# Second-level Strassen for the m6 products, with right-hand forms streamed from DRAM and reworked slot, bank and operand placement

A Trainium2 kernel in Tile, reviewed for correctness before it was run.

## The reference

~~~python
import numpy as np
def setup_inputs():
    m, k, n = 4096, 4096, 4096
    return {
        "a": np.random.randn(m, k).astype(np.float32),
        "b": np.random.randn(k, n).astype(np.float32),
        "bias": np.random.randn(n).astype(np.float32),
    }
def reference(a: np.ndarray, b: np.ndarray, bias: np.ndarray) -> np.ndarray:
    return np.tanh(np.matmul(a, b) + bias)
import numpy as _np_drawn
_drawn = setup_inputs
def setup_inputs():
    _np_drawn.random.seed(43460892)
    return _drawn()
~~~

## The kernel before

This version passed the check below.

~~~python
from contextlib import ExitStack
import concourse.bass as bass
import concourse.tile as tile
from concourse import mybir
from concourse._compat import with_exitstack
from concourse.bass import ds
P = 128
QP = 32
NB = 512
NCW = 2 * NB
T = 16
TB = 4
TP = T // 2
PLAIN = 3
WARM = 8
fp32 = mybir.dt.float32
fp16 = mybir.dt.float16
bf16 = mybir.dt.bfloat16
ADD = mybir.AluOpType.add
SUB = mybir.AluOpType.subtract
MUL = mybir.AluOpType.mult
TANH = mybir.ActivationFunctionType.Tanh
COPY = mybir.ActivationFunctionType.Copy
PRODUCTS = {
    0: ("m2", "s2", "b11"),
    2: ("m5", "s5", "b22"),
    4: ("m3", "a11", "d3"),
    5: ("m1", "s1", "d1"),
    6: ("m4", "a22", "d4"),
    8: ("m6", "s6", "e6"),
    10: ("m7", "s7", "e7"),
}
SLOTS = 7
LEAD = 3
FIRST = {0: 6, 2: 0, 4: 4, 5: 5, 6: 2, 8: 8, 10: 10}
LAST = (ds(0, 384), ds(384, 128))
TWICE = {1: ("m3", "m4"), 2: ("m3", "m4"), 3: ("m3", "m4")}
TWO = {"m3": ("a11", "d3", "c", 0), "m4": ("a22", "d4", "d", 1)}
PLACE = {
    "m3": {"s2": 0, "s5": 1, "s1": 2, "s6": 3, "s7": 0},
    "m4": {"s2": 1, "s5": 2, "s1": 0, "s6": 3, "s7": 1},
}
OVER = {"e6": (0, 1), "e7": (1, 0)}
HALF = (ds(0, NB // 2), ds(NB // 2, NB // 2))
QUADS = ("a11", "a12", "a21", "a22")
ORDER = "ABCCBAABCCBAABCCBAABCCBA"
ROWS = {"A": (0, 1), "B": (2, 3), "C": (4, 5)}
CTILES = (("e7_2", "e6_2"), ("e7_3", "e6_3"))
@with_exitstack
def kernel_body(
    ctx: ExitStack,
    tc: tile.TileContext,
    a: bass.AP,
    b: bass.AP,
    bias: bass.AP,
    out: bass.AP,
):
    nc = tc.nc
    M, K = a.shape
    K2, N = b.shape
    assert (M, K, K2, N) == (4096, 4096, 4096, 4096)
    NC = N // NCW
    NP = M // (2 * P)
    KQ = K // 4
    singles = ctx.enter_context(tc.tile_pool(name="singles", bufs=1))
    bops = ctx.enter_context(tc.tile_pool(name="bops", bufs=1))
    quads = ctx.enter_context(tc.tile_pool(name="quads", bufs=2))
    sums = ctx.enter_context(tc.tile_pool(name="sums", bufs=3))
    wide = ctx.enter_context(tc.tile_pool(name="wide", bufs=8))
    temps = ctx.enter_context(tc.tile_pool(name="temps", bufs=2))
    outs = ctx.enter_context(tc.tile_pool(name="outs", bufs=3))
    psum = ctx.enter_context(tc.tile_pool(name="psum", bufs=1, space=bass.MemoryType.PSUM))
    dram = ctx.enter_context(tc.tile_pool(name="dram", bufs=1, space=bass.MemoryType.DRAM))
    ctx.enter_context(tc.manual_schedule())
    def tt(out_, in0, in1, op):
        nc.vector.tensor_tensor(out=out_, in0=in0, in1=in1, op=op)
    zeros = singles.tile([P, NB], fp16, name="zeros")
    ident = singles.tile([P, P], fp16, name="ident")
    scratch = [dram.tile([P, 4, T, P], fp16, name=f"scratch_{i}") for i in range(NP)]
    def bank(n, s, what):
        two = items[n][2] is not None
        if what == "w":
            return banks[5 + 2 * (n % 2)]
        if what == "z":
            return banks[4 + 2 * (n % 2) + (s if two else 0)]
        return banks[(0 if what == "d" else 2) + (s if two else n % 2)]
    items = []
    for c in range(NC):
        order = list(range(NP)) if c % 2 == 0 else list(range(NP - 1, -1, -1))
        duo = tuple(order[:2])
        if c > 0:
            items += [(c, duo, 0, True), (c, duo, 1, True)]
        items += [(c, (i,), None, False) for i in order[2 if c else PLAIN:-2]]
        duo = tuple(reversed(order[-2:]))
        if c < NC - 1:
            items += [(c, duo, 0, False), (c, duo, 1, False)]
        else:
            items += [(c, (i,), None, False) for i in order[-2:]]
    early = {*range(5, NP)}
    partner, twos = {}, {}
    for c in TWICE:
        alone = [
            n for n, item in enumerate(items)
            if item[0] == c and item[2] is None and (c > 1 or item[1][0] in early)
        ]
        alone = alone[: len(alone) // 2 * 2]
        partner.update(zip(alone[::2], alone[1::2]))
        twos.update({n: [i for i in TWICE[c] if i == "m3" or n > alone[1]] for n in alone})
    second = {v: k for k, v in partner.items()}
    def by_two(n, what):
        return what in twos.get(n, ())
    def again(n):
        return items[n][3]
    def stays(n):
        return n + 2 < len(items) and items[n + 2][3]
    def natural(n):
        c, pairs, part, _ = items[n]
        return not again(n) and (c == 0 or (c == 1 and pairs[0] not in early))
    def kept(n):
        c, pairs, part, _ = items[n]
        return natural(n) and (c == 1 or pairs[0] in early)
    nat, aset = {}, {}
    def load_nat(n, r):
        c, pairs, part, _ = items[n]
        for u in range(2):
            if n < LEAD:
                tl = wide.tile([P, 4, KQ // 2], fp16, name="nat", tag="wide")
                for q in (0, 2, 1, 3):
                    src = a[ds((2 * pairs[0] + r) * P, P), ds(q * KQ + u * KQ // 2, KQ // 2)]
                    nc.gpsimd.dma_start(
                        out=tl[ds(q * QP, QP), :, :],
                        in_=src.rearrange("(mb p) k -> p mb k", p=QP),
                    )
            elif part is None:
                tl = wide.tile([P, 2, KQ], fp16, name="nat", tag="wide")
                for q in (0, 2, 1, 3):
                    src = a[ds((2 * pairs[0] + r) * P + u * 2 * QP, 2 * QP), ds(q * KQ, KQ)]
                    nc.gpsimd.dma_start(
                        out=tl[ds(q * QP, QP), :, :],
                        in_=src.rearrange("(mb p) k -> p mb k", p=QP),
                    )
            else:
                tl = wide.tile([P, 4, KQ // 2], fp16, name="nat", tag="wide")
                for q in (0, 2, 1, 3):
                    src = a[ds((2 * pairs[u] + r) * P, P), ds(q * KQ + part * KQ // 2, KQ // 2)]
                    nc.gpsimd.dma_start(
                        out=tl[ds(q * QP, QP), :, :],
                        in_=src.rearrange("(mb p) k -> p mb k", p=QP),
                    )
            nat[n, r, u] = tl
    def quad(n, name):
        if name not in aset[n]:
            aset[n][name] = quads.tile([P, T, P], fp16, name=name, tag=name)
        return aset[n][name]
    def transpose(dst, src, lowest):
        nb, tb = src.shape[2], src.shape[3] // QP
        split = [(0, nb, "P mb b (t x) -> P mb b t x")]
        if lowest:
            split = [(0, 1, "P mb b (x t) -> P mb b t x"), (1, nb - 1, split[0][2])]
        for b0, n, order in split:
            if n:
                nc.vector.transpose(
                    dst[:, ds(b0 * tb, n * tb), :].rearrange(
                        "P (b t) (mb p) -> P mb b t p", t=tb, p=QP
                    ),
                    src[:, :, ds(b0, n), :].rearrange(order, t=tb),
                )
    def turn(n, name, u):
        c, pairs, part, _ = items[n]
        r, h = int(name[1]) - 1, int(name[2]) - 1
        src = nat[n, r, u].rearrange("P mb (b h k) -> P mb b h k", h=2, k=TB * QP)[:, :, :, h, :]
        if part is None and n >= LEAD:
            dst = quad(n, name)[:, :, ds(u * 2 * QP, 2 * QP)]
        else:
            dst = quad(n, name)[:, ds(u * TP, TP), :]
        transpose(dst, src, h == 0 and not part and not (u and n < LEAD))
    def stored(n, name):
        c, pairs, part, _ = items[n]
        i = QUADS.index(name)
        if part is None:
            return [(quad(n, name), scratch[pairs[0]][:, i, :, :])]
        return [
            (quad(n, name)[:, ds(s * TP, TP), :], scratch[p][:, i, ds(part * TP, TP), :])
            for s, p in enumerate(pairs)
        ]
    def keep(n, name):
        if kept(n):
            for here, there in stored(n, name):
                nc.sync.dma_start(out=there, in_=here)
    def fetch(n, name):
        for here, there in stored(n, name):
            nc.sync.dma_start(out=here, in_=there)
    def asum(n, name, half=None):
        s = aset[n]
        x, y = {
            "s2": ("a21", "a22"), "s5": ("a12", "a11"), "s1": ("a22", "a11"),
            "s6": ("a21", "a11"), "s7": ("a22", "a12"),
        }[name]
        over = {"s6": "a21", "s7": "a12"}.get(name)
        if half == 1:
            pass
        elif over is None or stays(n):
            s[name] = sums.tile([P, T, P], fp16, name=name, tag="sum")
        else:
            s[name] = s[over]
        ts_ = ds(0, T) if half is None else ds(half * TP, TP)
        tt(s[name][:, ts_], s[x][:, ts_], s[y][:, ts_], SUB)
    bop, raw = {}, {}
    side = bops.tile([P, TB, NCW], fp16, name="side", tag="side")
    def new_bop(name, blk):
        if blk == 0 and name in ("b11", "e6"):
            bop[name, blk] = side[:, :, ds(0 if name == "b11" else NB, NB)]
        else:
            bop[name, blk] = bops.tile([P, TB, NB], fp16, name=f"{name}_{blk}", tag=f"{name}_{blk}")
        return bop[name, blk]
    def load_b(dst, c, blk, h, j, nt=TB):
        off = b.offset + (2 * blk + h) * TB * QP * N + c * NCW + j * NB
        dx, dt = (1, QP) if h or blk else (TB, 1)
        for t in range(0, TB, nt):
            for q in (0, 2, 1, 3):
                src = bass.AP(
                    tensor=b.tensor, offset=off + (q * KQ + t * dt) * N,
                    ap=[[dx * N, QP], [dt * N, nt], [1, NB]],
                )
                nc.gpsimd.dma_start(out=dst[ds(q * QP, QP), ds(t, nt)], in_=src)
    def load_raw(name, c, blk):
        raw[name, blk] = wide.tile([P, TB, NB], fp16, name=name, tag="wide")
        nt = TB // 2 if c == 2 and name == "b21" else TB
        load_b(raw[name, blk], c, blk, *((0, 1) if name == "b12" else (1, 0)), nt)
    def load_op(name, c, blk):
        load_b(new_bop(name, blk), c, blk, *((0, 0) if name == "b11" else (1, 1)))
    def bsum(name, blk):
        x, y, op = {
            "d3": ("b12", "b22", ADD), "d1": ("b11", "b22", SUB), "d4": ("b11", "b21", ADD),
            "e6": ("b11", "b12", ADD), "e7": ("b21", "b22", ADD),
        }[name]
        x, y = (bop[i, blk] if (i, blk) in bop else raw[i, blk] for i in (x, y))
        tt(new_bop(name, blk), x, y, op)
    bias_bc = singles.tile([P, NCW], fp32, name="bias_bc")
    def load_bias(c):
        nb = NB if c == NC - 1 else NCW
        for n0 in range(0, NCW, nb):
            src = bias[ds(c * NCW + n0, nb)]
            nc.sync.dma_start(
                out=bias_bc[:, ds(n0, nb)],
                in_=bass.AP(tensor=src.tensor, offset=src.offset, ap=[[0, P], *src.ap]),
            )
    def bias_parts():
        x = bops.tile([2 * QP, 2, NB], fp32, name="x", tag="d1_1")
        parts = bops.tile([2 * QP, 3, NB], bf16, name="parts", tag="d4_1")
        pick = bops.tile([2 * QP, 2, P], bf16, name="pick", tag="e6_1")
        nc.vector.memset(zeros, 0.0)
        nc.vector.memset(ident, 1.0)
        nc.vector.memset(x[:, 0], 0.0)
        nc.sync.dma_start(out=x[::QP, 0], in_=bias[:NCW].rearrange("(j n) -> j n", n=NB))
        nc.vector.memset(pick, 0.0)
        for j in range(2):
            nc.vector.memset(pick[ds(j * QP, 1), j], 1.0)
        return x, parts, pick
    def split_bias(i, x, parts, pick):
        if i == 0:
            nc.vector.tensor_scalar(
                out=parts[:, 0], in0=x[:, 0], scalar1=3e38, scalar2=-3e38,
                op0=mybir.AluOpType.min, op1=mybir.AluOpType.max,
            )
            tt(x[:, 1], x[:, 0], parts[:, 0], SUB)
        else:
            nc.vector.tensor_copy(parts[:, 1], x[:, 1])
            tt(parts[:, 2], x[:, 1], parts[:, 1], SUB)
    def spread_bias(x, parts, pick):
        ps = [psum.tile([P, NB], fp32, name="spread", tag=f"ps_{4 + j}") for j in range(2)]
        for i in range(3):
            for j in range(2):
                nc.tensor.matmul(ps[j], pick[:, j], parts[:, i], start=i == 0, stop=i == 2)
        for j in range(2):
            nc.scalar.copy(bias_bc[:, ds(j * NB, NB)], ps[j])
    state, asides = {}, {}
    def last_product(n, left, right):
        c, (pair,), part, _ = items[n]
        st = state[n, 0]
        for to, half, queue in ((st["v"], LAST[0], nc.sync), (st["w"], LAST[1], nc.scalar)):
            for t in range(T):
                nc.tensor.matmul(
                    to[:, half], aset[n][left][:, t, :], bop[right, t // TB][:, t % TB, half],
                    start=False, stop=t == T - 1, skip_group_check=True,
                )
            o = new_out()
            nc.scalar.activation(o[:, half], to[:, half], TANH)
            queue.dma_start(
                out=out[ds((2 * pair + 1) * P, P), ds(c * NCW + NB + half.start, half.size)],
                in_=o[:, half],
            )
    def product(n, what, left, right):
        c, pairs, part, _ = items[n]
        for s, pair in enumerate(pairs):
            st = state.setdefault((n, s), {})
            where = {"m2": "z", "m5": "z", "m1": "z", "m7": "z", "m3": "c", "m4": "d", "m6": "v"}[what]
            if n < LEAD:
                where = {"m1": "w", "m7": "w"}.get(what, where)
            st[where] = bank(n, s, where)
            ts_ = range(T) if part is None else range(TP)
            for i, t in enumerate(ts_):
                at = aset[n][left][:, t + s * TP, :]
                tb = t if part is None else part * TP + t
                bt = bop[right, tb // TB][:, tb % TB, :]
                nc.tensor.matmul(
                    st[where], at, bt,
                    start=(what == "m2" or n < LEAD and what == "m1") and i == 0, stop=i == len(ts_) - 1,
                    skip_group_check=True,
                )
            if n < LEAD:
                lead_after(n, what, st)
            else:
                after(n, s, what, st)
    def store(o, pair, r, c, j):
        nc.sync.dma_start(
            out=out[ds((2 * pair + r) * P, P), ds(c * NCW + j * NB, NB)], in_=o
        )
    def new_out():
        return outs.tile([P, NB], fp32, name="o", tag="o")
    def result(src, *where):
        o = new_out()
        nc.scalar.activation(o, src, TANH)
        store(o, *where)
    def after(n, s, what, st):
        c, pairs, part, _ = items[n]
        pair = pairs[s]
        first, last = part in (None, 0), part in (None, 1)
        if what == "m2":
            add21 = bias_bc[:, :NB] if first else asides[pair][0]
            add12 = bias_bc[:, NB:] if first else asides[pair][1]
            st["d"] = bank(n, s, "d")
            if by_two(n, "m4"):
                st["ds"] = temps.tile([P, NB], fp32, name="ds", tag="ds")
                tt(st["ds"], st["z"], add21, ADD)
            else:
                tt(st["d"], st["z"], add21, ADD)
            st["s"] = temps.tile([P, NB], fp32, name="s", tag="sc")
            tt(st["s"], st["z"], add12, SUB)
        elif what == "m5":
            st["c"] = bank(n, s, "c")
            if by_two(n, "m3"):
                tt(st["s"], st["z"], st["s"], SUB)
                if n in second:
                    twice_after(n, "m3")
            else:
                tt(st["c"], st["z"], st["s"], SUB)
        elif what == "m3":
            if last:
                st["cs"] = temps.tile([P, NB], fp32, name="cs", tag="sc")
                nc.scalar.copy(st["cs"], st["c"])
                if not first:
                    tt(st["cs"], st["cs"], asides[pair][2], ADD)
                result(st["c"], pair, 0, c, 1)
            else:
                asides[pair] = [
                    tl[:, i]
                    for tl in (wide.tile([P, 2, NB], fp32, name="aside", tag="wide") for _ in range(2))
                    for i in range(2)
                ]
                nc.scalar.copy(asides[pair][1], st["c"])
        elif what == "m1":
            if last:
                st["v"] = bank(n, s, "v")
                if n in partner:
                    twice(n, "m3", 2)
                if n < len(items) - 1:
                    tt(st["v"], st["cs"], st["z"], SUB)
                else:
                    st["w"] = bank(n - 1, s, "z")
                    for to, half in ((st["v"], LAST[0]), (st["w"], LAST[1])):
                        tt(to[:, half], st["cs"][:, half], st["z"][:, half], SUB)
            else:
                st["v"] = bank(n, s, "v")
                nc.scalar.activation(st["v"], st["z"], COPY, scale=-1.0)
        elif what == "m4":
            if last:
                st["ds"] = temps.tile([P, NB], fp32, name="ds", tag="ds")
                nc.scalar.copy(st["ds"], st["d"])
                if not first:
                    tt(st["ds"], st["ds"], asides[pair][3], ADD)
                result(st["d"], pair, 1, c, 0)
            else:
                nc.scalar.copy(asides[pair][0], st["d"])
        elif what == "m6":
            if last:
                result(st["v"], pair, 1, c, 1)
            else:
                nc.scalar.copy(asides[pair][2], st["v"])
        else:
            if last:
                if n in twos and n + 2 < len(items) and not again(n + 2) and not natural(n + 2):
                    fetch(n + 2, "a12")
                o = new_out()
                tt(o, st["ds"], st["z"], SUB)
                nc.scalar.activation(o, o, TANH)
                store(o, pair, 0, c, 0)
            else:
                nc.scalar.activation(asides[pair][3], st["z"], COPY, scale=-1.0)
    lefts, rights, away = [], {}, {}
    def new_right(what, *names):
        for name in names:
            rights[what, name] = wide.tile([P, TP, NB // 2], fp16, name="g", tag="wide")
    def new_lefts():
        lefts[:] = [
            tl[:, ds(i * TP, TP)]
            for tl in (wide.tile([P, T, P], fp16, name="h", tag="wide") for _ in range(2))
            for i in range(2)
        ]
    def quarter(what, r, j, i):
        return bop[TWO[what][1], 2 * r + i][:, :, HALF[j]]
    def twice_right(what, name):
        x, y, op = {
            "d1": ((0, 0), (1, 1), SUB), "d4": ((0, 0), (1, 0), ADD), "d3": ((0, 1), (1, 1), ADD),
            "e6": ((0, 0), (0, 1), ADD), "e7": ((1, 0), (1, 1), ADD),
        }[name]
        over = OVER.get(name)
        for i in range(2):
            if (what, name) in rights:
                to = rights[what, name][:, ds(i * TB, TB)]
            else:
                to = quarter(what, *over, i)
            tt(to, quarter(what, *x, i), quarter(what, *y, i), op)
    def move(what, c, out_):
        for name, (r, j) in OVER.items():
            if out_:
                away[what, c, name] = dram.tile([P, TP, NB // 2], fp16, name=f"away_{what}_{c}_{name}")
            for i in range(2):
                there = away[what, c, name][:, ds(i * TB, TB)]
                here = quarter(what, r, j, i)
                nc.sync.dma_start(*(there, here) if out_ else (here, there))
    def twice_left(n, what, name):
        left = TWO[what][0]
        p, q = ([aset[i][left][:, ds(h * TP, TP)] for h in range(2)] for i in (n, partner[n]))
        x, y = {
            "s2": (q[0], q[1]), "s5": (p[1], p[0]), "s1": (q[1], p[0]),
            "s6": (q[0], p[0]), "s7": (p[1], q[1]),
        }[name]
        tt(lefts[PLACE[what][name]], x, y, SUB)
    def twice_clear(n, what):
        where = TWO[what][2]
        for i, j in ((n, 1), (partner[n], 0)):
            nc.scalar.copy(bank(i, 0, where)[:, HALF[j]], zeros[:, HALF[0]])
    def twice(n, what, group):
        left_, right_, where, wh = TWO[what]
        p, q = bank(n, 0, where), bank(partner[n], 0, where)
        w = banks[5 + 2 * (n % 2)][:, HALF[wh]]
        def one(to, left, right):
            over = OVER.get(right, right)
            for t in range(TP):
                if isinstance(left, str):
                    at = lefts[PLACE[what][left]][:, t]
                else:
                    at = aset[left[0]][left_][:, left[1] * TP + t]
                if (what, right) in rights:
                    bt = rights[what, right][:, t]
                else:
                    bt = quarter(what, *over, t // TB)[:, t % TB]
                nc.tensor.matmul(
                    to, at, bt, start=False, stop=t == TP - 1, skip_group_check=True
                )
        if group == 0:
            one(q[:, HALF[0]], "s2", (0, 0))
            one(p[:, HALF[1]], "s5", (1, 1))
            x = new_out()[:, HALF[0]]
            nc.scalar.copy(x, q[:, HALF[0]])
            tt(w, x, p[:, HALF[1]], ADD)
        elif group == 1:
            one(w, "s1", "d1")
            one(q[:, HALF[0]], (partner[n], 1), "d4")
            one(p[:, HALF[1]], (n, 0), "d3")
            x = new_out()[:, HALF[0]]
            nc.scalar.copy(x, w)
            tt(p[:, HALF[0]], q[:, HALF[0]], x, SUB)
            tt(q[:, HALF[1]], p[:, HALF[1]], x, SUB)
        if group in (2, 3):
            one(p[:, HALF[0]], "s7", "e7")
        if group in (2, 4):
            one(q[:, HALF[1]], "s6", "e6")
        if group in (2, 3):
            twice_after(n, what)
        if group in (2, 4) and what == "m4":
            twice_after(partner[n], what)
    def twice_after(n, what):
        c, (pair,), part, _ = items[n]
        st = state[n, 0]
        if what == "m3":
            st["cs"] = temps.tile([P, NB], fp32, name="cs", tag="sc")
            tt(st["cs"], st["c"], st["s"], ADD)
            result(st["cs"], pair, 0, c, 1)
        else:
            tt(st["ds"], st["ds"], st["d"], ADD)
            result(st["ds"], pair, 1, c, 0)
    def lead_bias(n):
        nc.scalar.copy(bank(n, 0, "d"), bias_bc[:, :NB])
    def set_aside(st):
        st["zs"] = temps.tile([P, NB], fp32, name="zs", tag="sc")
        nc.scalar.copy(st["zs"], st["z"])
    def lead_add(n):
        c, (pair,), part, _ = items[n]
        st = state[n, 0]
        if n == 0:
            set_aside(st)
        tt(st["d"], st["d"], st["zs"], ADD)
        st["ds"] = temps.tile([P, NB], fp32, name="ds", tag="ds")
        nc.scalar.copy(st["ds"], st["d"])
    def lead_after(n, what, st):
        c, (pair,), part, _ = items[n]
        if what == "m2":
            st["c"] = bank(n, 0, "c")
            tt(st["c"], bias_bc[:, NB:], st["z"], SUB)
            if n:
                set_aside(st)
        elif what == "m3":
            st["cs"] = temps.tile([P, NB], fp32, name="cs", tag="sc")
            nc.scalar.copy(st["cs"], st["c"])
            result(st["d"], pair, 1, c, 0)
        elif what == "m1":
            st["v"] = st["c"]
            tt(st["v"], st["cs"], st["w"], SUB)
        elif what == "m5":
            o = new_out()
            tt(o, st["cs"], st["z"], ADD)
            nc.scalar.activation(o, o, TANH)
            store(o, pair, 0, c, 1)
            tt(st["ds"], st["ds"], st["z"], SUB)
        elif what == "m6":
            result(st["v"], pair, 1, c, 1)
        elif what == "m7":
            o = new_out()
            tt(o, st["ds"], st["w"], SUB)
            nc.scalar.activation(o, o, TANH)
            store(o, pair, 0, c, 0)
    work = {}
    def at_slot(slot, f, *args):
        work.setdefault(slot, []).append((f, args))
    def prepare(n):
        s0 = SLOTS * (n - 1)
        part = items[n][2]
        if again(n):
            at_slot(s0, lambda: aset[n].update((i, aset[n - 2][i]) for i in QUADS))
        elif natural(n):
            loads = {0: (-5, -4), 1: (4, 5), 2: (6, 7)}.get(n, (s0 - 7, s0 - 4))
            for r in (1, 0):
                at_slot(loads[1 - r], load_nat, n, r)
                if n == 1 and r:
                    at_slot(loads[0], store_ends, "A")
            turns = {
                0: (("a22", (-2, -1)), ("a21", (-2, -1)), ("a11", (3, 3)), ("a12", (3, 4))),
                1: (("a22", (5, 6)), ("a21", (5, 6)), ("a11", (8, 9)), ("a12", (8, 9))),
                2: (("a22", (10, 10)), ("a21", (12, 12)), ("a11", (14, 14)), ("a12", (15, 15))),
                3: (("a22", (15, 15)), ("a21", (17, 17)), ("a11", (18, 18)), ("a12", (19, 19))),
            }.get(n, [(i, (s0 + x, s0 + y)) for i, (x, y) in {
                "a22": (0, 0), "a21": (2, 2), "a11": (3, 4), "a12": (5, 5)
            }.items()])
            for name, at in turns:
                at_slot(at[0], turn, n, name, 0)
            for name, at in turns:
                at_slot(at[1], turn, n, name, 1)
                if n == 0 and name == "a22":
                    at_slot(-1, asum, n, "s2", 0)
                if n:
                    at_slot(at[1], keep, n, name)
        else:
            behind = n - 2 in partner
            for name, at in (
                ("a22", 1 if behind and by_two(n - 2, "m4") else 0), ("a21", 1),
                ("a11", -1 if n in second else 0 if behind else 2), ("a12", 4),
            ):
                if name != "a12" or n - 2 not in twos:
                    at_slot(s0 + at, fetch, n, name)
        late = stays(n)
        end_ = n == len(items) - 1
        sums_at = {"s2": 4, "s5": 6, "s1": 9}
        sums_at["s6"] = 12 if late else 13 if end_ else 8
        sums_at["s7"] = 15 if late else 12 if end_ else 13
        if n == 0:
            at_slot(-1, asum, n, "s2", 1)
            sums_at = {"s1": 10, "s5": 11, "s6": 12, "s7": 13}
        elif n == 1:
            sums_at = {"s2": 6, "s1": 9, "s5": 9, "s6": 13, "s7": 15}
        elif n == 2:
            sums_at = {"s2": 6, "s1": 8, "s5": 9, "s6": 12, "s7": 13}
        elif n == 3:
            sums_at["s2"] = 3
        elif n - 2 in partner and by_two(n - 2, "m4"):
            sums_at["s2"] = 3
        if n - 2 in twos and n not in twos and part is None:
            sums_at["s5"] = 8
        for name, at in sums_at.items():
            at_slot(s0 + at, asum, n, name)
        if n < LEAD:
            at_slot(s0 + 11, lead_add, n)
            if n:
                at_slot(s0 + 4, lead_bias, n)
    def change(c, part, n):
        s0 = SLOTS * n
        blks = (2 * part, 2 * part + 1)
        for i, blk in enumerate(blks):
            at_slot(s0 + 1, load_op, "b11", c, blk)
            at_slot(s0 + 3, load_op, "b22", c, blk)
            at_slot(s0 + (4 if part else -3), load_raw, "b12", c, blk)
            at_slot(s0 + (8 if part else -2), load_raw, "b21", c, blk)
            s1 = s0 + 2 * part + i
            at_slot(s1 + 8, bsum, "d3", blk)
            at_slot(s1 + 9, bsum, "e6", blk)
            at_slot(s1 + 11, bsum, "d1", blk)
            at_slot(s1 + 12, bsum, "d4", blk)
            at_slot(s1 + 13, bsum, "e7", blk)
    mb = {}
    def opening_b(i, *js):
        for j in js or (0, 1):
            name = f"b{i % 2 + 1}{j + 1}"
            if i % 2 == j:
                load_op(name, 0, i // 2)
            else:
                load_raw(name, 0, i // 2)
    def right(kt, j):
        i, t = divmod(kt, TB)
        name = f"b{i % 2 + 1}{j + 1}"
        return (bop if i % 2 == j else raw)[name, i // 2][:, t, :]
    def down(m, j, k0, k1, fresh=False, stop=False):
        for kt in range(k0, k1):
            nc.tensor.matmul(
                mb[m % 4, j], aq[m, kt // T][:, kt % T, :], right(kt, j),
                start=fresh and kt == k0, stop=stop and kt == k1 - 1, skip_group_check=True,
            )
    aq = {}
    for h in range(2):
        for m in range(4):
            aq[m, h] = quads.tile([P, T, P], fp16, name=f"o{QUADS[m]}", tag=QUADS[m])
        for m in ROWS["C"]:
            aq[m, h] = bops.tile([P, T, P], fp16, name="ao", tag=CTILES[h][m - 4])
    rest = [(temps, "sc"), (temps, "ds"), (outs, "o"), (temps, "sc"), (temps, "ds"), (outs, "o"), (outs, "o")]
    taken = [0]
    def narrow(name):
        pool, tag = rest[taken[0] % len(rest)]
        taken[0] += 1
        return pool.tile([P, NB], fp32, name=name, tag=tag)
    spill = {}
    def put_aside(m, j):
        spill[m, j] = narrow("spill")
        nc.scalar.copy(spill[m, j], mb[m % 4, j])
    def bring_back(m, j):
        nc.scalar.copy(mb[m % 4, j], spill.pop((m, j)))
    def add_bias(m, aside):
        for j in range(2):
            to = spill[m, j] if aside else mb[m, j]
            tt(to, to, bias_bc[:, ds(j * NB, NB)], ADD)
    landed = {}
    def land(key, m, k0, nk, nrow=2):
        tl = sums.tile([P, 4 * nrow, nk * QP], fp16, name="land", tag="sum")
        for q in (0, 2, 1, 3):
            src = a[ds(m * P, nrow * P), ds(q * KQ + k0 * QP, nk * QP)]
            nc.gpsimd.dma_start(
                out=tl[ds(q * QP, QP)], in_=src.rearrange("(mb p) k -> p mb k", p=QP)
            )
        landed[key] = (tl, m, k0, nk)
    def turn_in(key, rows, k0=None, nk=None):
        tl, m0, l0, ln = landed[key]
        k0, nk = (l0, ln) if k0 is None else (k0, nk)
        for m in rows:
            src = tl[:, ds(4 * (m - m0), 4), ds((k0 - l0) * QP, nk * QP)]
            transpose(
                aq[m, k0 // T][:, ds(k0 % T, nk), :],
                src.rearrange("P mb (b k) -> P mb b k", k=min(nk, TB) * QP), k0 == 0,
            )
    def fill(n, w):
        ps = psum.tile([P, NB], fp32, name="warm", tag="ps_3")
        for i in range(n):
            nc.tensor.matmul(
                ps[:, ds(0, w)], zeros[:, :P], zeros[:, :w], start=i == 0, stop=i == n - 1
            )
    first = sums.tile([P, 4, 4, TB * QP], fp16, name="first", tag="sum")
    coarse = [bops.tile([P, 4, TB * QP], fp32, name="coarse", tag=t) for t in ("d3_1", "d3_2")]
    def load_first(m, queue, out_):
        src = a[ds(m * P, P), :].rearrange("p (q k) -> p q k", q=4)[:, :, ds(0, TB * QP)]
        queue.dma_start(out=out_, in_=src)
    load_first(0, nc.sync, coarse[0])
    load_first(1, nc.scalar, coarse[1])
    bias_tiles = bias_parts()
    fill(WARM, NB)
    load_first(2, nc.gpsimd, first[:, 2])
    nc.gpsimd.affine_select(
        out=ident, in_=ident, compare_op=mybir.AluOpType.is_equal, fill=0.0,
        base=0, pattern=[[-1, P]], channel_multiplier=1,
    )
    load_first(3, nc.gpsimd, first[:, 3])
    new_bop("b11", 0)
    raw["b12", 0] = side[:, :, ds(NB, NB)]
    for t in range(0, TB, 2):
        for q in (0, 2, 1, 3):
            src = bass.AP(
                tensor=b.tensor, offset=b.offset + (q * KQ + t) * N,
                ap=[[TB * N, QP], [N, 2], [1, NCW]],
            )
            nc.gpsimd.dma_start(out=side[ds(q * QP, QP), ds(t, 2), :], in_=src)
    land("C0", 4, 0, TP)
    opening_b(1)
    land("B1", 2, TB, TP)
    def turn_first(m, copy):
        if m < 2:
            copy(first[:, m], coarse[m])
        if m == 0:
            split_bias(0, *bias_tiles)
        tp = psum.tile([P, TB, P], fp16, name="tp", tag=f"ps_{4 + m}")
        for t in range(TB):
            nc.tensor.transpose(tp[:, t, :], first[:, m, :].rearrange("P q (x t) -> P t (q x)", t=TB)[:, t], ident)
        for t in range(0, TB, 2):
            copy(aq[m, 0][:, ds(t, 2), :], tp[:, ds(t, 2), :])
    turn_first(0, nc.vector.tensor_copy)
    fill(1, NB)
    turn_first(1, nc.scalar.copy)
    fill(3, NB)
    split_bias(1, *bias_tiles)
    turn_first(2, nc.vector.tensor_copy)
    fill(1, NB)
    turn_first(3, nc.scalar.copy)
    spread_bias(*bias_tiles)
    fill(2, NB)
    land("A1", 0, TB, TP)
    opening_b(2)
    for m in range(4):
        for j in range(2):
            mb[m, j] = psum.tile([P, NB], fp32, name=f"ps_{2 * m + j}", tag=f"ps_{2 * m + j}")
    banks = [mb[i] for i in ((3, 0), (0, 0), (2, 1), (1, 0), (2, 0), (0, 1), (3, 1), (1, 1))]
    ends = {}
    def end(m, j):
        if m in ROWS["C"]:
            if m not in ends:
                ends[m] = wide.tile([P, 2, NB], fp32, name="ends", tag="wide")
            o = ends[m][:, j]
        else:
            ends[m, j] = o = narrow("o") if m in ROWS["B"] or (m, j) == (0, 1) else new_out()
        nc.scalar.activation(o, mb[m % 4, j], TANH)
    def store_ends(g):
        for j in range(2):
            for m in reversed(ROWS[g]):
                nc.gpsimd.dma_start(
                    out=out[ds(m * P, P), ds(j * NB, NB)],
                    in_=ends[m][:, j] if g == "C" else ends[m, j],
                )
    def visit(v):
        g = ORDER[v]
        i = ORDER[:v].count(g)
        rows = ROWS[g]
        across = [(m, j) for j in range(2) for m in rows]
        if v == 0:
            for m in range(4):
                for j in range(2):
                    down(m, j, 0, 2, True)
        if i == 0 and g in "AB":
            for m, j in across:
                down(m, j, 2, TB, stop=True)
                if g == "A":
                    put_aside(m, j)
            return
        leaves = g != "B" and g != ORDER[v + 1]
        if i == 7:
            across = [(m, j) for j in range(2) for m in reversed(rows)]
        for m, j in across if v > 4 else [(m, j) for m in rows for j in range(2)]:
            down(m, j, TB * i, TB * (i + 1), i == 0, leaves or i == 7)
            if i == 7:
                end(m, j)
                if (m, j) == (3, 0):
                    lead_bias(0)
                if g == "B":
                    bring_back(*next(iter(spill)))
            elif leaves:
                put_aside(m, j)
            other = m + 4 if g == "A" else m - 4
            if leaves and i < 7 and (other, j) in spill:
                bring_back(other, j)
    def last_visit(j):
        for m in ROWS["A"]:
            down(m, j, 7 * TB, 8 * TB, stop=True)
            end(m, j)
    for slot, f, *args in (
        (-22, turn_in, "C0", (4, 5)),
        (-21, add_bias, 2, False), (-21, add_bias, 3, False),
        (-20, add_bias, 0, True), (-20, add_bias, 1, True),
        (-20, land, "C2", 4, TP, TP), (-20, opening_b, 3),
        (-19, turn_in, "B1", (2,), TB, 2), (-19, turn_in, "B1", (2,), TB + 2, 2),
        (-19, turn_in, "B1", (3,), TB, TB),
        (-18, turn_in, "A1", (0,), TB, 2), (-18, turn_in, "A1", (0,), TB + 2, 2),
        (-18, turn_in, "A1", (1,), TB, TB), (-18, turn_in, "A1", (0, 1), TP, TB),
        (-17, turn_in, "B1", (2, 3), TP, TB),
        (-17, land, "B3", 2, 3 * TB, TP), (-17, land, "A3", 0, 3 * TB, TP), (-17, opening_b, 4),
        (-17, add_bias, 4, True), (-17, add_bias, 5, True), (-17, bsum, "d4", 0),
        (-16, turn_in, "C2", (4, 5)),
        (-15, land, "C4", 4, T, TP), (-15, opening_b, 5),
        (-15, bsum, "d3", 0), (-15, bsum, "e6", 0), (-14, bsum, "d1", 0), (-14, bsum, "e7", 0),
        (-13, turn_in, "B3", (2, 3), 3 * TB, TB), (-13, turn_in, "B3", (2, 3), T, TB),
        (-13, turn_in, "A3", (0, 1), 3 * TB, TB), (-13, turn_in, "A3", (0, 1), T, TB),
        (-12, land, "B5", 2, 5 * TB, TP), (-12, land, "A5", 0, 5 * TB, TP), (-12, opening_b, 6),
        (-12, bsum, "d4", 1), (-12, bsum, "d3", 1), (-11, bsum, "e6", 1), (-11, bsum, "d1", 1),
        (-10, turn_in, "C4", (4, 5)), (-10, bsum, "e7", 1),
        (-9, land, "C6", 4, 6 * TB, TP), (-9, opening_b, 7),
        (-9, bsum, "d4", 2), (-8, bsum, "d3", 2), (-8, bsum, "e6", 2),
        (-7, turn_in, "B5", (2, 3)), (-7, turn_in, "A5", (0, 1)),
        (-6, land, "AB7", 0, 7 * TB, TB, 4),
        (-6, bsum, "d1", 2), (-6, bsum, "e7", 2),
        (-4, turn_in, "C6", (4, 5)),
        (-3, bsum, "d4", 3), (-3, bsum, "d3", 3), (-3, bsum, "d1", 3),
        (-2, turn_in, "AB7", (2, 3)),
        (0, turn_in, "AB7", (0, 1)), (0, bsum, "e6", 3), (1, bsum, "e7", 3),
        (0, store_ends, "B"), (7, store_ends, "C"),
    ):
        at_slot(slot, f, *args)
    for n in range(len(items)):
        aset[n] = {}
        prepare(n)
    for c in range(1, NC):
        n = next(n for n in range(len(items)) if items[n][0] == c)
        change(c, 0, n - 2)
        change(c, 1, n - 1)
        at_slot(SLOTS * (n - 1) + 3, load_bias, c)
    for c in TWICE:
        s0 = SLOTS * next(n for n in range(len(items)) if items[n][0] == c)
        at_slot(s0 + 10, rights.clear)
        at_slot(s0 + 10, new_right, "m3", "d1", "d4", "d3")
        for i, name in enumerate(("d1", "d4", "d3", "e6", "e7")):
            at_slot(s0 + 10 + i, twice_right, "m3", name)
        at_slot(s0 + 10, new_right, "m4", "d1")
        at_slot(s0 + 14, new_right, "m4", "d4", "d3")
        for at, name in ((15, "d1"), (16, "d4"), (17, "d3"), (28, "e6"), (29, "e7")):
            at_slot(s0 + at, twice_right, "m4", name)
        at_slot(s0 + 14, new_lefts)
        if c < NC - 1:
            s1 = SLOTS * max(n for n in partner if items[n][0] == c)
            for what, there, back in (("m3", 6, 13 if c == 1 else 6), ("m4", 10, 14)):
                at_slot(s0 + there, move, what, c, True)
                at_slot(s1 + back, move, what, c, False)
    groups = {}
    for n in partner:
        s0 = SLOTS * n
        for name, at in (("s2", 1), ("s5", 1), ("s1", 2), ("s6", 3), ("s7", 4)):
            at_slot(s0 + at, twice_left, n, "m3", name)
        at_slot(s0 + 2, twice_clear, n, "m3")
        groups[s0 + 2] = (n, "m3", 0)
        groups[s0 + 4] = (n, "m3", 1)
        if by_two(n, "m4"):
            for name, at in (("s2", 4), ("s5", 5), ("s1", 6), ("s6", 6), ("s7", 7)):
                at_slot(s0 + at, twice_left, n, "m4", name)
            at_slot(s0 + 5, twice_clear, n, "m4")
            groups[s0 + 6] = (n, "m4", 0)
            groups[s0 + 7] = (n, "m4", 1)
            if partner[n] == len(items) - 1:
                groups[s0 + 8] = (n, "m4", 3)
                groups[s0 + 13] = (n, "m4", 4)
            else:
                groups[s0 + 8] = (n, "m4", 2)
    for slot in range(1 - len(ORDER), SLOTS * len(items) + 4):
        for f, args in work.get(slot, ()):
            f(*args)
        if slot < 0:
            visit(slot + len(ORDER) - 1)
        elif slot == 3:
            last_visit(0)
            last_visit(1)
        for pos, p in PRODUCTS.items():
            n, r = divmod(slot - pos, SLOTS)
            if r == 0 and 0 <= n < len(items):
                if n < LEAD:
                    product(n, *PRODUCTS[FIRST[pos]])
                elif p[0] in ("m3", "m4") and by_two(n, p[0]):
                    pass
                elif n < len(items) - 1 or p[0] not in ("m6", "m7"):
                    product(n, *p)
                elif p[0] == "m6":
                    product(n, *PRODUCTS[10])
                else:
                    last_product(n, *PRODUCTS[8][1:])
        if slot in groups:
            twice(*groups[slot])
_INS = ['a', 'b', 'bias']
_OUTS = [((4096, 4096), 'float32')]
def kernel(**inputs):
    import numpy as _np
    import concourse.bacc as _bacc
    import concourse.tile as _tile
    from concourse import mybir as _mybir
    from concourse.bass_utils import run_bass_kernel_spmd as _run
    nc = _bacc.Bacc("TRN2", target_bir_lowering=False, num_devices=1)
    arrays, args = {}, []
    for name in _INS:
        a = _np.ascontiguousarray(inputs[name])
        if a.dtype.kind in "iu":
            a = a.astype(_np.int64)
        arrays[f"in_{name}_dram"] = a
        args.append(nc.dram_tensor(f"in_{name}_dram", a.shape, _mybir.dt.from_np(a.dtype), kind="ExternalInput").ap())
    for i, (shape, dtype) in enumerate(_OUTS):
        dt = _mybir.dt.from_np(_np.dtype(dtype))
        args.append(nc.dram_tensor(f"out_{i}_dram", shape, dt, kind="ExternalOutput").ap())
    with _tile.TileContext(nc) as tc:
        kernel_body(tc, *args)
    r = _run(nc, [arrays], core_ids=[0])
    got = tuple(r.results[0][f"out_{i}_dram"] for i in range(len(_OUTS)))
    return got[0]
~~~

## The change

The change extends the second-level Strassen split, already used for m3 and m4, to the m6 product of most item pairs in columns 1 to 3. SBUF has no room for seven more right-hand forms. They are therefore built once per column, parked in DRAM, and streamed back through the three e6 tiles in the order in which the matmuls use them. The e6 blocks are saved and later restored, and the freed half of `side` holds the first item's s6. The m6 partial sums use the two "w" PSUM banks, which are idle at that time.

~~~diff
--- before.py
+++ after.py
@@ -34,12 +34,15 @@
 LEAD = 3
 FIRST = {0: 6, 2: 0, 4: 4, 5: 5, 6: 2, 8: 8, 10: 10}
 LAST = (ds(0, 384), ds(384, 128))
 TWICE = {1: ("m3", "m4"), 2: ("m3", "m4"), 3: ("m3", "m4")}
-TWO = {"m3": ("a11", "d3", "c", 0), "m4": ("a22", "d4", "d", 1)}
+TWO = {"m3": ("a11", "d3", "c", 0), "m4": ("a22", "d4", "d", 1), "m6": ("s6", "e6", "w", None)}
+STREAMED = (1, 2, 3)
+STREAM = ((1, 1), (0, 0), "d3", "d4", "d1", "e7", "e6")
 PLACE = {
     "m3": {"s2": 0, "s5": 1, "s1": 2, "s6": 3, "s7": 0},
     "m4": {"s2": 1, "s5": 2, "s1": 0, "s6": 3, "s7": 1},
+    "m6": {"s2": 0, "s5": 2, "s1": 1, "s6": 3, "s7": 2},
 }
 OVER = {"e6": (0, 1), "e7": (1, 0)}
 HALF = (ds(0, NB // 2), ds(NB // 2, NB // 2))
 QUADS = ("a11", "a12", "a21", "a22")
@@ -96,17 +99,22 @@
             items += [(c, duo, 0, False), (c, duo, 1, False)]
         else:
             items += [(c, (i,), None, False) for i in order[-2:]]
     early = {*range(5, NP)}
-    partner, twos = {}, {}
+    partner, twos, streams = {}, {}, {}
     for c in TWICE:
         alone = [
             n for n, item in enumerate(items)
             if item[0] == c and item[2] is None and (c > 1 or item[1][0] in early)
         ]
         alone = alone[: len(alone) // 2 * 2]
         partner.update(zip(alone[::2], alone[1::2]))
         twos.update({n: [i for i in TWICE[c] if i == "m3" or n > alone[1]] for n in alone})
+        if c in STREAMED:
+            streams[c] = alone[2 : -2 if c == NC - 1 else None : 2]
+            for n in streams[c]:
+                twos[n].append("m6")
+                twos[n + 1].append("m6")
     second = {v: k for k, v in partner.items()}
     def by_two(n, what):
         return what in twos.get(n, ())
     def again(n):
@@ -189,8 +197,10 @@
                 nc.sync.dma_start(out=there, in_=here)
     def fetch(n, name):
         for here, there in stored(n, name):
             nc.sync.dma_start(out=here, in_=there)
+    def by_four(x):
+        return x if len(x.shape) == 4 else x.rearrange("p (a b) m -> p a b m", b=TB)
     def asum(n, name, half=None):
         s = aset[n]
         x, y = {
             "s2": ("a21", "a22"), "s5": ("a12", "a11"), "s1": ("a22", "a11"),
@@ -198,8 +208,12 @@
         }[name]
         over = {"s6": "a21", "s7": "a12"}.get(name)
         if half == 1:
             pass
+        elif name == "s6" and n in partner and by_two(n, "m6"):
+            s[name] = side[:, :, ds(NB, NB)].rearrange("p a (b m) -> p a b m", m=P)
+            tt(s[name], by_four(s[x]), by_four(s[y]), SUB)
+            return
         elif over is None or stays(n):
             s[name] = sums.tile([P, T, P], fp16, name=name, tag="sum")
         else:
             s[name] = s[over]
@@ -430,46 +444,59 @@
                 here = quarter(what, r, j, i)
                 nc.sync.dma_start(*(there, here) if out_ else (here, there))
     def twice_left(n, what, name):
         left = TWO[what][0]
-        p, q = ([aset[i][left][:, ds(h * TP, TP)] for h in range(2)] for i in (n, partner[n]))
+        p, q = (
+            [by_four(aset[i][left])[:, ds(h * TP // TB, TP // TB)] for h in range(2)]
+            for i in (n, partner[n])
+        )
         x, y = {
             "s2": (q[0], q[1]), "s5": (p[1], p[0]), "s1": (q[1], p[0]),
             "s6": (q[0], p[0]), "s7": (p[1], q[1]),
         }[name]
-        tt(lefts[PLACE[what][name]], x, y, SUB)
+        tt(by_four(lefts[PLACE[what][name]]), x, y, SUB)
     def twice_clear(n, what):
         where = TWO[what][2]
         for i, j in ((n, 1), (partner[n], 0)):
             nc.scalar.copy(bank(i, 0, where)[:, HALF[j]], zeros[:, HALF[0]])
     def twice(n, what, group):
         left_, right_, where, wh = TWO[what]
         p, q = bank(n, 0, where), bank(partner[n], 0, where)
-        w = banks[5 + 2 * (n % 2)][:, HALF[wh]]
+        w = q[:, HALF[1]] if wh is None else banks[5 + 2 * (n % 2)][:, HALF[wh]]
         def one(to, left, right):
             over = OVER.get(right, right)
             for t in range(TP):
                 if isinstance(left, str):
                     at = lefts[PLACE[what][left]][:, t]
                 else:
-                    at = aset[left[0]][left_][:, left[1] * TP + t]
+                    at = by_four(aset[left[0]][left_])[:, left[1] * TP // TB + t // TB, t % TB]
                 if (what, right) in rights:
                     bt = rights[what, right][:, t]
                 else:
                     bt = quarter(what, *over, t // TB)[:, t % TB]
                 nc.tensor.matmul(
                     to, at, bt, start=False, stop=t == TP - 1, skip_group_check=True
                 )
-        if group == 0:
+            if what == "m6":
+                pull()
+        if group == 0 and what == "m6":
+            one(p[:, HALF[1]], "s5", (1, 1))
+            one(q[:, HALF[0]], "s2", (0, 0))
+        elif group == 0:
             one(q[:, HALF[0]], "s2", (0, 0))
             one(p[:, HALF[1]], "s5", (1, 1))
+        if group == 0:
             x = new_out()[:, HALF[0]]
             nc.scalar.copy(x, q[:, HALF[0]])
             tt(w, x, p[:, HALF[1]], ADD)
+        elif group == 5:
+            one(p[:, HALF[1]], (n, 0), "d3")
+            one(q[:, HALF[0]], (partner[n], 1), "d4")
         elif group == 1:
             one(w, "s1", "d1")
-            one(q[:, HALF[0]], (partner[n], 1), "d4")
-            one(p[:, HALF[1]], (n, 0), "d3")
+            if what != "m6":
+                one(q[:, HALF[0]], (partner[n], 1), "d4")
+                one(p[:, HALF[1]], (n, 0), "d3")
             x = new_out()[:, HALF[0]]
             nc.scalar.copy(x, w)
             tt(p[:, HALF[0]], q[:, HALF[0]], x, SUB)
             tt(q[:, HALF[1]], p[:, HALF[1]], x, SUB)
@@ -478,20 +505,55 @@
         if group in (2, 4):
             one(q[:, HALF[1]], "s6", "e6")
         if group in (2, 3):
             twice_after(n, what)
-        if group in (2, 4) and what == "m4":
+        if group in (2, 4) and what != "m3":
             twice_after(partner[n], what)
     def twice_after(n, what):
         c, (pair,), part, _ = items[n]
         st = state[n, 0]
         if what == "m3":
             st["cs"] = temps.tile([P, NB], fp32, name="cs", tag="sc")
             tt(st["cs"], st["c"], st["s"], ADD)
             result(st["cs"], pair, 0, c, 1)
+        elif what == "m6":
+            o = new_out()
+            nc.scalar.copy(o, st["v"])
+            tt(o, o, bank(n, 0, "w"), ADD)
+            nc.scalar.activation(o, o, TANH)
+            store(o, pair, 1, c, 1)
         else:
             tt(st["ds"], st["ds"], st["d"], ADD)
             result(st["ds"], pair, 1, c, 0)
+    forms, blocks, queue, pulled = {}, {}, [], [0]
+    def put_form(c, name):
+        forms[c, name] = dram.tile([P, TP, NB // 2], fp16, name=f"form_{c}_{STREAM.index(name)}")
+        for i in range(2):
+            here = ds(i * TB, TB)
+            if isinstance(name, tuple):
+                nc.gpsimd.dma_start(out=forms[c, name][:, here], in_=quarter("m6", *name, i))
+        if not isinstance(name, tuple):
+            stage = rights["m6", name] = rights["m4", ("d1", "d4", "d3")[STREAM.index(name) % 3]]
+            twice_right("m6", name)
+            nc.gpsimd.dma_start(out=forms[c, name], in_=stage)
+            del rights["m6", name]
+    def put_block(c, blk):
+        blocks[c, blk] = dram.tile([P, TB, NB], fp16, name=f"block_{c}_{blk}")
+        nc.gpsimd.dma_start(out=blocks[c, blk], in_=bop["e6", blk])
+    def begin(c):
+        queue.extend((c, name) for n in streams[c] for name in STREAM)
+        for i in range(3):
+            pull()
+    def pull():
+        if queue:
+            c, name = queue.pop(0)
+            pulled[0] += 1
+            rights["m6", name] = bops.tile(
+                [P, TP, NB // 2], fp16, name="form", tag=f"e6_{1 + pulled[0] % 3}"
+            )
+            nc.gpsimd.dma_start(out=rights["m6", name], in_=forms[c, name])
+    def bring_block(c, blk):
+        nc.gpsimd.dma_start(out=new_bop("e6", blk), in_=blocks[c, blk])
     def lead_bias(n):
         nc.scalar.copy(bank(n, 0, "d"), bias_bc[:, :NB])
     def set_aside(st):
         st["zs"] = temps.tile([P, NB], fp32, name="zs", tag="sc")
@@ -586,8 +648,10 @@
         elif n - 2 in partner and by_two(n - 2, "m4"):
             sums_at["s2"] = 3
         if n - 2 in twos and n not in twos and part is None:
             sums_at["s5"] = 8
+        if by_two(n, "m6"):
+            sums_at["s6"] = 10 if n in partner else 5
         for name, at in sums_at.items():
             at_slot(s0 + at, asum, n, name)
         if n < LEAD:
             at_slot(s0 + 11, lead_add, n)
@@ -822,9 +886,18 @@
         for i, name in enumerate(("d1", "d4", "d3", "e6", "e7")):
             at_slot(s0 + 10 + i, twice_right, "m3", name)
         at_slot(s0 + 10, new_right, "m4", "d1")
         at_slot(s0 + 14, new_right, "m4", "d4", "d3")
-        for at, name in ((15, "d1"), (16, "d4"), (17, "d3"), (28, "e6"), (29, "e7")):
+        later = 0
+        if c in STREAMED:
+            later = 8
+            for at, name in zip((15, 15, 15, 16, 17, 19, 20), STREAM):
+                at_slot(s0 + at, put_form, c, name)
+            for blk in range(4):
+                at_slot(s0 + 21, put_block, c, blk)
+                at_slot(SLOTS * streams[c][-1] + 15, bring_block, c, blk)
+            at_slot(s0 + 30, begin, c)
+        for at, name in ((15 + later, "d1"), (16 + later, "d4"), (17 + later, "d3"), (28, "e6"), (29, "e7")):
             at_slot(s0 + at, twice_right, "m4", name)
         at_slot(s0 + 14, new_lefts)
         if c < NC - 1:
             s1 = SLOTS * max(n for n in partner if items[n][0] == c)
@@ -836,21 +909,30 @@
         s0 = SLOTS * n
         for name, at in (("s2", 1), ("s5", 1), ("s1", 2), ("s6", 3), ("s7", 4)):
             at_slot(s0 + at, twice_left, n, "m3", name)
         at_slot(s0 + 2, twice_clear, n, "m3")
-        groups[s0 + 2] = (n, "m3", 0)
-        groups[s0 + 4] = (n, "m3", 1)
+        groups.setdefault(s0 + 2, []).append((n, "m3", 0))
+        groups.setdefault(s0 + 4, []).append((n, "m3", 1))
+        if by_two(n, "m6"):
+            for name, at in (("s5", 7), ("s2", 8), ("s1", 10), ("s6", 10), ("s7", 10)):
+                at_slot(s0 + at, twice_left, n, "m6", name)
+            at_slot(s0 + 8, twice_clear, n, "m6")
+            groups[s0 + 9] = [(n, "m6", 0)]
+            groups[s0 + 10] = [(n, "m6", 5)]
+            groups[s0 + 12] = [(n, "m6", 1)]
+            groups[s0 + 14] = [(n, "m6", 2)]
         if by_two(n, "m4"):
             for name, at in (("s2", 4), ("s5", 5), ("s1", 6), ("s6", 6), ("s7", 7)):
                 at_slot(s0 + at, twice_left, n, "m4", name)
             at_slot(s0 + 5, twice_clear, n, "m4")
-            groups[s0 + 6] = (n, "m4", 0)
-            groups[s0 + 7] = (n, "m4", 1)
+            groups[s0 + 6] = [(n, "m4", 0)]
+            groups[s0 + 7] = [(n, "m4", 1)]
             if partner[n] == len(items) - 1:
-                groups[s0 + 8] = (n, "m4", 3)
-                groups[s0 + 13] = (n, "m4", 4)
-            else:
-                groups[s0 + 8] = (n, "m4", 2)
+                groups[s0 + 8] = [(n, "m4", 3)]
+                groups[s0 + 13] = [(n, "m4", 4)]
+            else:
+                at = 9 if by_two(n, "m6") else 8
+                groups.setdefault(s0 + at, []).append((n, "m4", 2))
     for slot in range(1 - len(ORDER), SLOTS * len(items) + 4):
         for f, args in work.get(slot, ()):
             f(*args)
         if slot < 0:
@@ -862,18 +944,18 @@
             n, r = divmod(slot - pos, SLOTS)
             if r == 0 and 0 <= n < len(items):
                 if n < LEAD:
                     product(n, *PRODUCTS[FIRST[pos]])
-                elif p[0] in ("m3", "m4") and by_two(n, p[0]):
+                elif p[0] in ("m3", "m4", "m6") and by_two(n, p[0]):
                     pass
                 elif n < len(items) - 1 or p[0] not in ("m6", "m7"):
                     product(n, *p)
                 elif p[0] == "m6":
                     product(n, *PRODUCTS[10])
                 else:
                     last_product(n, *PRODUCTS[8][1:])
-        if slot in groups:
-            twice(*groups[slot])
+        for group in groups.get(slot, ()):
+            twice(*group)
 _INS = ['a', 'b', 'bias']
 _OUTS = [((4096, 4096), 'float32')]
 def kernel(**inputs):
     import numpy as _np
~~~

## The check

The check is the build for the chip, then a run in the instruction-level simulator with its race detector on. The run must end, and the outputs must be finite and agree with the reference within bounds. The ways it can end:

A. it passes
B. a data race: two accesses to the same memory (SBUF, PSUM or DRAM) that nothing orders, a PSUM bank conflict among them
C. a semaphore race: a wait that different increments can meet, or an increment or clear that is not ordered with a wait and can change what the wait sees
D. deadlock or hang: instructions wait on each other for ever, whether the build finds the cycle, the simulator stops, or the run times out
E. NaN or inf turns up in an output or on the way
F. wrong values: finite, but they differ from the reference by more than the check allows
G. a read of memory that was never written or still holds another tile's data, or an access out of bounds
H. the build refuses the kernel: no space, an operand or instruction that the hardware rules do not allow, or a check of the builder such as low-precision accumulation
I. the chip stops the program with an error

## The review, before the run

Item numbering, worked out first. Column 0 is n = 0–12, column 1 is 13–28, column 2 is 29–44 and column 3 is 45–60. Duo items (`part` not None) are 11–14, 27–30 and 43–46. `streams` is {1: 17, 19, 21; 2: 33…41; 3: 49…57}. The first member n of every pair is odd.

**PSUM banks (highest risk).** For m6, `p = bank(n, 0, "w")` is banks[7] and `q` is banks[5]. They are live from `twice_clear` at 7n+8 to group 2 at 7n+14.
- m4's `w` is also bank 7, second half. It is dead after the copy at 7n+7, before the clear. Safe.
- m3's `w` for the next pair is first written at 7n+16. Safe.
- `v` sits in banks 3 and 2 until 7n+14. The next m3 clear is at 7n+16, and a plain successor writes `c` at 7(n+2)+2. Safe.
- All matmuls here use `start=False`. Banks 5 and 7 had their written-bits set across all columns by the LEAD m1 products. Safe.
- A single item's z is bank 4 or 6. A duo item's z is `banks[4 + 2 * (n % 2) + (s if two else 0)]`, which for odd n is banks 6 **and 7**.

Column 2 has this last case. Its final stream pair is 41/42, and item 43 is a duo. `groups[s0 + 14]` for n=41 is slot 287+14 = 301. Item 43's m2 is at slot 7·43 = 301. Within a slot the `PRODUCTS` loop runs before `for group in groups.get(slot, ())`.

So m2 of item 43, s=1, goes to bank 7 with `start=True`, over all 512 columns, while `p` still holds the m6 sums. The Trainium skill's PSUM page says such a first matmul clears the bits of the bank and overwrites the data.

Group 2 then adds s7·e7 into the first half of bank 7. `twice_after(41, "m6")` adds that bank to `v` and stores it. Rows 3200–3327, columns 2560–3071 therefore receive item 43's m2 in place of the m6 result.

The reverse damage also occurs. Item 43's later m5 and m1 accumulate onto a z polluted in its first 256 columns. That spoils the r=0 output tiles of pair 14.

Tile orders every one of these accesses in program order, so there is no race and no NaN. The values are finite and wrong. Pre-tanh values are tens in size, so the tanh errors reach about 2.

Column 1 (slot 161, item 23) and column 3 (slot 413, item 59) are followed by singles, whose z is bank 6 only. They are not hit.

**e6 tiles and streaming.**
- The last plain m6 before streaming is at s0+29, `begin` is at s0+30, and s6 enters `side` at s0+31.
- `pull()` follows each `one`, and form k+3 takes form k's tag. STREAM order equals use order: (1,1), (0,0), d3, d4, d1, e7, e6.
- `bring_block` at 7·last+15 follows group 2 and precedes the next plain m6 (169, 309, 421). Safe.

**Stages.** `rights["m4", …]` serve as staging at s0+15…20. Their m4 contents come at s0+23…25 and are first used at s0+35. DMA reads against DVE rewrites are tracked. Safe.

**`lefts` places.** m6 uses 2, 0, 1, 3, 2 at 7n+7, +8, +10, +10, +10. Each follows the last read of the m4 or m6 operand it replaces. Safe.

**s6.** It is computed at 7n+3 for n and 7n+5 for the partner, after s2 has read a21. It is read last at 7n+10, before the a21 fetch at 7n+15. Safe.

**Wide slots and queues.** The two h tiles now live to 7n+14. The six g slots cover the nat loads at 154–161 and the raw loads at 298–299, so no slot cycle is visible. The gpsimd DMAs wait on earlier PE, DVE and DMA work.

**Shapes.** `by_four` gives [128,4,4,128] or [128,2,4,128] on both sides. The index `left[1] * TP // TB + t // TB` is right. Three free dimensions fit `tensor_tensor`.

**Numerics.** The algebra of groups 0, 5, 1, 2 matches the m3 version. The extra fp16 sums are mild.

The place that deserves the least trust is bank 7 at slot 301, shared by m6 group 2 of pair 41 and m2 of duo item 43.

A 5%, B 3%, C 1%, D 5%, E 1%, F 80%, G 2%, H 3%, I 0%

Forecast: F.

## The result

The version gave wrong values.

~~~text
output 0 (4096, 4096): relative error 1.082e-01 (under 2e-2 is asked for); farthest at (3200, 2561): 1.0 for -1.0
~~~

## The repair

A later version passed the same check. Against the failing version:

~~~diff
--- before.py
+++ after.py
@@ -117,6 +117,8 @@
     second = {v: k for k, v in partner.items()}
     def by_two(n, what):
         return what in twos.get(n, ())
+    def alters(n):
+        return by_two(n, "m6") and items[n + 2][2] is not None
     def again(n):
         return items[n][3]
     def stays(n):
@@ -649,6 +651,8 @@
             sums_at["s2"] = 3
         if n - 2 in twos and n not in twos and part is None:
             sums_at["s5"] = 8
+        if n in second and alters(second[n]):
+            sums_at["s7"] = 11
         if by_two(n, "m6"):
             sums_at["s6"] = 10 if n in partner else 5
         for name, at in sums_at.items():
@@ -919,7 +923,7 @@
             groups[s0 + 9] = [(n, "m6", 0)]
             groups[s0 + 10] = [(n, "m6", 5)]
             groups[s0 + 12] = [(n, "m6", 1)]
-            groups[s0 + 14] = [(n, "m6", 2)]
+            groups[s0 + (13 if alters(n) else 14)] = [(n, "m6", 2)]
         if by_two(n, "m4"):
             for name, at in (("s2", 4), ("s5", 5), ("s1", 6), ("s6", 6), ("s7", 7)):
                 at_slot(s0 + at, twice_left, n, "m4", name)
@@ -942,6 +946,10 @@
             last_visit(1)
         for pos, p in PRODUCTS.items():
             n, r = divmod(slot - pos, SLOTS)
+            if p[0] == "m7" and alters(second.get((slot - 6) // SLOTS)):
+                n, r = divmod(slot - 6, SLOTS)
+            elif p[0] == "m7" and r == 0 and alters(second.get(n)):
+                continue
             if r == 0 and 0 <= n < len(items):
                 if n < LEAD:
                     product(n, *PRODUCTS[FIRST[pos]])
~~~

## Which parts matter

Each of these was run through the same check:

- only the part of the repair at lines 120 to 120 (from `def again(n):`) of the failing version: gave wrong values, as before
- the repair without its part at lines 652 to 652 (from `if by_two(n, "m6"):`) of the failing version: passed the check
- the repair without its part at lines 922 to 922 (from `groups[s0 + 14] = [(n, "m6", 2)]`) of the failing version: gave wrong values, as before
- the repair without its part at lines 945 to 945 (from `if r == 0 and 0 <= n < len(items):`) of the failing version: passed the check

## Why

**The fault.** Two live accumulations share PSUM bank 7 in one slot. The lines involved are these:

- `twice` puts the m6 sums in `bank(n, 0, "w")`, which is `banks[5 + 2 * (n % 2)]`.
- A duo item puts its z in `banks[4 + 2 * (n % 2) + (s if two else 0)]`.
- `groups[s0 + 14] = [(n, "m6", 2)]` finishes and reads the m6 sums.

Column 2 holds items 29 to 44. Its singles are 31 to 42 (pairs 2 to 13) and its closing duo items are 43 and 44. The last streamed pair is therefore 41 and 42.

For n = 41, `p` is banks[7]. For item 43, s = 1, z is also banks[7]. Group 2 of n = 41 is at slot 7·41 + 14 = 301, and m2 of item 43 is at slot 7·43 = 301. The slot loop runs `for pos, p in PRODUCTS.items():` before `for group in groups.get(slot, ()):`.

**Order of events in slot 301.**

1. m2 of item 43, s = 1, starts on bank 7 with `start=True`. It overwrites all 512 columns, which still held the unfinished m6 sums of item 41.
2. `one(p[:, HALF[0]], "s7", "e7")` adds to the first 256 columns of that m2 result.
3. `twice_after(41, "m6")` runs `tt(o, o, bank(n, 0, "w"), ADD)` and stores tanh of the sum.

That store goes to pair 12, r = 1, c = 2, j = 1. Its rows start at 25·128 = 3200 and its columns at 2·1024 + 512 = 2560. The reported point (3200, 2561) lies in this tile, and "1.0 for -1.0" is a tanh with the wrong sign. All accesses follow program order, so no race is reported.

**A second effect.** After step 2, z of item 43, s = 1 carries the foreign s7·e7 in its first 256 columns. Its m5, m1 and m7 accumulate on top of it. By the code, half the columns of both r = 0 tiles of pair 14 go wrong, while in the r = 1, j = 1 tile the term cancels.

The tool names no point there. If the relative error is a ratio of norms, a variance estimate gives about 0.08 for the first tile alone and about 0.11 for both effects. The reported 1.082e-01 agrees with the second figure. The metric is not defined in anything printed above, so this is support only.

**Other columns.** The last m6 groups of columns 1 and 3 fall at slots 161 and 413, with items 23 and 59. Both are singles, whose z is bank 6.

**The repair.** `groups[s0 + (13 if alters(n) else 14)] = [(n, "m6", 2)]` removes the fault. `alters` is true for a first member only at n = 41. Group 2 then runs in slot 300: both m6 banks are finished and read before item 43's m2 first writes bank 7. The v of item 42 is ready, since its m1 is at slot 299.

This is a cure, because the two lifetimes no longer overlap. The runs agree: without this line the values are wrong as before. The definition of `alters` alone changes nothing, but the line needs it.

The earlier `sums_at["s7"] = 11` and the move of item 42's m7 from slot 304 to slot 300 are each not needed to pass the check: the repair without the one passed, and so did the repair without the other. Leaving out both together was not run.

## On a chip

It would do the same harm on a chip: that order is in the program, and the matmul with `start=True` overwrites the bank whatever else lives there. This rests on the code and on the Trainium skill's PSUM page, which says that a group whose accumulation bits are cleared by another's first matmul gives wrong numbers without any error.

## The review in hindsight

The review named the cause and the right letter. The deciding step was to compute the bank of a duo item as well as of a single: "for odd n is banks 6 **and 7**". It then put both instructions in slot 301 and read the order inside the slot: "Within a slot the `PRODUCTS` loop runs before `for group in groups.get(slot, ())`."

The predicted rows 3200–3327 and columns 2560–3071 contain the reported point. Checking the ends of columns 1 and 3 separately showed why only column 2 is hit.

One small imprecision is in "Item 43's later m5 and m1 accumulate onto a z polluted in its first 256 columns. That spoils the r=0 output tiles of pair 14." The r = 0, j = 0 tile gets the foreign term through m7 and `asides[pair][3]`. What m1 carries cancels in `st["cs"]`. The affected tiles are named correctly all the same.

## What to carry to other kernels

When a change borrows PSUM banks that are idle in the steady state, compute the bank of every kind of item that can follow, above all at the last trip, where a different kind of item begins. Compare the last read of the borrowed bank with the first write of the next owner, down to the order of loops inside one slot. A tool that enforces program order need not object when that order itself is wrong; here the values showed it.
